# A change to a kernel

A Trainium2 kernel in Tile. Each change is traced through the code before it is run; then its result is given, and at the end why.

## The inputs

From the reference program:

~~~python
D_MODEL = 1024
BATCH = 1
SEQ = 512
DEPTH = 4
CTX_LEN = 256
GRID_W = 64
N_MIXERS = 3
WIDTH = D_MODEL
POOL_WINDOWS = (2, 4, 8, 16)
N_POOL_GROUPS = 4
POOL_GROUP = WIDTH // N_POOL_GROUPS
HEAD_DIM = 64
N_HEADS = WIDTH // HEAD_DIM
WIN_ROWS_MAX = 8
WIN_COLS = 16
CONV_WIDTH = 3
EPS = 1e-6
N_POOL_LAYERS = (DEPTH + 2) // 3
N_NA_LAYERS = (DEPTH + 1) // 3
N_CONV_LAYERS = DEPTH // 3
DEPTH_2 = 2
AXIS_DIM = HEAD_DIM // 2
ATTN_WIDTH = D_MODEL // 2
N_Q_HEADS = ATTN_WIDTH // HEAD_DIM
N_KV_HEADS = N_Q_HEADS // 4
KV_WIDTH = N_KV_HEADS * HEAD_DIM
FOURIER_WIDTH = D_MODEL // 4
FOURIER_GROUP = 64
N_FOURIER_GROUPS = FOURIER_WIDTH // FOURIER_GROUP
GMLP_WIDTH = D_MODEL // 4
GMLP_HEAD = 64
N_GMLP_HEADS = GMLP_WIDTH // GMLP_HEAD
CHUNK = 128
Q_BLOCK = 128
MIX_WIDTH = ATTN_WIDTH + FOURIER_WIDTH + GMLP_WIDTH
IN_WIDTH = ATTN_WIDTH + 2 * KV_WIDTH + FOURIER_WIDTH + 2 * GMLP_WIDTH
D_FF = 4 * D_MODEL
ROPE_THETA = 10000.0
_drawn_inputs = setup_inputs
def setup_inputs(seed=0):
    out = dict(first_inputs(seed))
    for name, value in second_inputs(seed + 1).items():
        if name != "x":
            out[name + "_2"] = value
    return out
def setup_inputs(seed=0):
    import zlib
    import numpy as np
    out = dict(_drawn_inputs(seed))
    spreads = {}
    factors = {'ctx': 2.821,
     'norm_g': 4.098,
     'ada_b': 3.607,
     'na_rpb': 8.0,
     'conv_db': 8.0,
     'final_g': 2.781,
     'ctx_2': 5.621,
     'norm1_g_2': 8.0,
     'norm2_g_2': 4.55,
     'q_norm_g_2': 8.0,
     'k_norm_g_2': 8.0,
     'gmlp_v_g_2': 8.0,
     'b_spatial_2': 8.0}
    for name, (base, spread) in spreads.items():
        noise = np.random.default_rng([zlib.crc32(name.encode()), seed]).standard_normal(out[name].shape)
        drawn = base * np.exp(spread * noise) if base else spread * noise
        out[name] = __import__('jax').numpy.asarray(drawn.astype(out[name].dtype))
    for name, factor in factors.items():
        out[name] = (out[name] * factor).astype(out[name].dtype)
    return out
~~~

## The kernel

This version passes the check below. Parts that the changes do not touch are left out, as marked.

~~~python
import numpy as np
import concourse.bacc as bacc
import concourse.bass as bass
import concourse.tile as tile
# ... lines 5 to 10 stand in the diff
D = 1024
SX = 512
SC = 256
EPS = 1e-6
NEG = -3e38
PCOL = {}
# ... lines 17 to 40 stand in the diff
RTOT = RB + 29312
class Kern:
    def __init__(self, tc, I, out, dbg=None, stop=None):
        self.tc, self.nc, self.I, self.out, self.dbg, self.stop = tc, tc.nc, I, out, dbg, stop
# ... lines 45 to 48 left out
        self.locked = set()
        self.smc = 0
    def s(self, off, n):
        assert off + n <= FTOT
        return self.A[:, off:off + n]
    def r(self, off, n):
        assert off + n <= RTOT
        return self.B[:, off:off + n]
    def small(self, n):
        if self.smc + n > NSMALL:
            self.smc = 0
        a = self.A[:, SMALL + self.smc:SMALL + self.smc + n]
        self.smc += n
# ... lines 62 to 70 stand in the diff
                best = (t, b)
        b = best[1]
        self.clock += 1
# ... lines 74 to 76 left out
    def ps(self, n=1):
        b = self.banks(n)
        return self.P[:, b * 512:(b + n) * 512]
# ... lines 80 to 83 left out
    def par(self, name, i=0, n=1):
        o = PAR + PCOL[name] + i
        return self.A[:, o:o + n]
    def raw(self):
        self.rc += 1
        return self.s(WR + self.rc % NW * 1024, 1024)
    def wload(self, src):
# ... lines 91 to 94 left out
        raw = self.raw()[:, 0:n]
# ... lines 96 to 101 left out
    def mm3(self, ps, wh, wl, pairs, first, last):
        mm = self.nc.tensor.matmul
# ... lines 104 to 109 left out
    def proj(self, src, act, rngs, korder=range(8)):
        h, lo = self.wload(src)
        nb = (rngs[-1][1] + 511) // 512
        ps = self.ps(nb)
        korder = list(korder)
        for i, k in enumerate(korder):
            ah, al = act[k]
# ... lines 117 to 135 stand in the diff
            nc.scalar.activation(out=acc[:, lo:hi], in_=src, func=AF.Square)
            return
        nc.scalar.activation(out=tmp[:, lo:hi], in_=src, func=AF.Square)
# ... lines 139 to 149 stand in the diff
        r, t = self.small(n), self.small(n)
        nc.vector.tensor_scalar(out=v, in0=src, scalar1=scale, scalar2=eps, op0=ALU.mult, op1=ALU.add)
        nc.scalar.activation(out=r, in_=v, func=AF.Sqrt)
        nc.vector.reciprocal(r, r)
        nc.vector.tensor_tensor(out=t, in0=r, in1=r, op=ALU.mult)
        nc.vector.tensor_tensor(out=t, in0=t, in1=v, op=ALU.mult)
# ... lines 156 to 173 stand in the diff
        self.touch(b, nb)
    def gains(self, name, i, slot, sc):
        nc = self.nc
        self.gc = (getattr(self, "gc", -1) + 1) % 4
        g = self.s(GT + self.gc * 16, 16).rearrange("p (k c) -> p k c", c=2)
        nc.vector.scalar_tensor_tensor(
            out=g, in0=self.mod(slot)[:, sc:sc + 8, :], scalar=1.0,
            in1=self.par(name, i, 8).unsqueeze(2).to_broadcast([128, 8, 2]), op0=ALU.add, op1=ALU.mult)
        return g
    def modulated(self, k, src, R, lo, hi, G, sh, cond, h, perm=False, sub=True):
        nc = self.nc
        hh, hl = h[k]
        t = self.s(FB + k % 2 * 768 + lo, hi - lo)
        if perm:
            nc.vector.scalar_tensor_tensor(
                out=t.rearrange("p (c r) -> p r c", r=8), in0=src.rearrange("p (r c) -> p r c", r=8),
                scalar=G[:, k, cond:cond + 1], in1=R[:, lo:hi].rearrange("p (r c) -> p r c", r=8),
                op0=ALU.mult, op1=ALU.mult)
        else:
            nc.vector.scalar_tensor_tensor(out=t, in0=src, scalar=G[:, k, cond:cond + 1], in1=R[:, lo:hi],
                                           op0=ALU.mult, op1=ALU.mult)
        s = self.mod(sh[0])[:, sh[1] + k, cond:cond + 1]
        nc.scalar.activation(out=hh[:, lo:hi], in_=t, func=AF.Identity, bias=s)
        nc.vector.scalar_tensor_tensor(out=hl[:, lo:hi], in0=t, scalar=s, in1=hh.bitcast(F32)[:, lo:hi],
                                       op0=ALU.add, op1=ALU.subtract)
    def pairs(self, base, n, width):
        return [(self.r(base + 2 * i * width, width), self.r(base + (2 * i + 1) * width, width))
                for i in range(n)]
    def X(self, k):
        return self.s(XB + k * SX, SX)
    def C(self, k):
        return self.s(CB + k * SC, SC)
    def scratch(self):
        b = FTOT - 3 * 768
        return self.s(b, 768), self.s(b + 768, 768), self.s(b + 1536, 768)
    def finish_norm(self, T, G, sh, hw=768, perm=False, nx=True):
        acc, t0, t1 = self.scratch()
# ... lines 211 to 217 stand in the diff
            if T > 512:
                self.modulated(k, self.C(k), R, 512, 768, G, sh, 1, h)
        self.unlock(b, nb)
        return h
    def square_all(self, k, T):
        acc, t0, t1 = self.scratch()
        t = (t0, t1)[k % 2]
        nc = self.nc
        if k == 0:
            nc.scalar.activation(out=acc[:, 0:512], in_=self.X(k), func=AF.Square)
            if T > 512:
                nc.scalar.activation(out=acc[:, 512:768], in_=self.C(k), func=AF.Square)
            return
        nc.scalar.activation(out=t[:, 0:512], in_=self.X(k), func=AF.Square)
        if T > 512:
            nc.scalar.activation(out=t[:, 512:768], in_=self.C(k), func=AF.Square)
        eng = nc.vector if k == 7 else nc.gpsimd
        eng.tensor_tensor(out=acc[:, 0:T], in0=acc[:, 0:T], in1=t[:, 0:T], op=ALU.add)
    def residual(self, k, ps, slot, gt, T):
        nc = self.nc
        m = self.mod(slot)
        nc.vector.scalar_tensor_tensor(out=self.X(k), in0=ps[:, 0:512], scalar=m[:, gt + k, 0:1], in1=self.X(k),
                                       op0=ALU.mult, op1=ALU.add)
# ... lines 241 to 254 stand in the diff
        base += 2 * PW
        sg = [self.s(base + i * 768, 768) for i in range(2)]
        end = 8 + 512 + 16 + 256 + 8 if T > 512 else 528
        for u in ub:
            nc.gpsimd.memset(u[:, 0:8], 0.0)
            nc.gpsimd.memset(u[:, 520:536 if T > 512 else 528], 0.0)
            if T > 512:
# ... lines 262 to 264 left out
        for gi in order:
            w = 2 << gi
            for e in range(2):
# ... lines 268 to 273 left out
                src, a, half = u, 0, 1
                for lv in range(gi + 1):
# ... lines 276 to 280 left out
                    else:
                        q = 1 << (lv - 1)
                        lo, hi = lo + q, hi - q
                        nc.gpsimd.tensor_tensor(out=dst[:, lo:hi], in0=src[:, lo - q:hi - q],
                                                in1=src[:, lo + q:hi + q], op=ALU.add)
                    src = dst
                ed = self.s(EDGE + gi * 16, 16).rearrange("p (a b) -> p a b", b=8)
# ... lines 288 to 294 stand in the diff
            sgs = []
            for e in range(2):
                t = 2 * gi + e
# ... lines 298 to 300 left out
                nc.scalar.activation(out=g[:, 0:T], in_=ps[:, 0:T], func=AF.Silu)
                sgs.append(g)
            wh, wl = self.wload(I["pool_grp"][j, gi])
            for e in range(2):
                t = 2 * gi + e
                ps = self.ps(len(rn))
                for kk in range(2):
                    o = kk * 256 + e * 128
                    dh, dl = d[kk]
                    prs = [(ps[:, a:b], dh[:, a + z:b + z], dl[:, a + z:b + z])
# ... lines 311 to 334 stand in the diff
        Qb = [(self.r(base + 2 * i * 576, 576), self.r(base + (2 * i + 1) * 576, 576)) for i in range(NQ)]
        base += NQ * 2 * 576
        Kb = [self.r(base + i * 768, 768) for i in range(NQ)]
        base += NQ * 768
        Vb = [self.r(base + i * 512, 512).rearrange("p (h x) -> p h x", h=4) for i in range(6)]
        base += 6 * 512
        ptb = base
# ... lines 342 to 351 left out
        for pr in range(8):
            if pr % 2 == 0:
                g = pr // 2
                w = [self.wload(I["na_v"][g, q]) for q in range(2)]
                for t in range(6):
                    ps = self.ps(1)[:, 0:256]
                    for k in range(8):
                        wh, wl = [x[:, (k % 4) * 256:(k % 4) * 256 + 256] for x in w[k // 4]]
                        ah, al = [x[:, t * 128:(t + 1) * 128] for x in h[k]]
                        mm = nc.tensor.matmul
# ... lines 362 to 369 left out
            QK = []
            for e in range(2):
                qh, ql = Qb[(hc + e) % NQ]
                src = ps[64 * e:64 * e + 64, 0:512]
# ... lines 374 to 380 left out
            for e in range(2):
                kb = Kb[(hc + e) % NQ]
                src = ps[64 * e:64 * e + 64, 0:768]
                nc.scalar.activation(out=kb[0:64, :], in_=src, func=AF.Copy)
                nc.vector.tensor_tensor(out=kb[64:128, :], in0=src, in1=kb.bitcast(F32)[0:64, :], op=ALU.subtract)
            for e in range(2):
# ... lines 387 to 393 left out
                for b in range(4):
# ... lines 395 to 402 left out
                    mm = nc.tensor.matmul
# ... lines 404 to 410 left out
                    bias = bt[:, 0:3:2, :] if b < 3 else bt[:, 1:3, :]
# ... lines 412 to 434 left out
                for kt in range(4):
                    bs = slice(0, 4, 3) if kt == 0 else slice(kt - 1, kt + 1)
                    for pt in (pth, ptl):
                        ops.append((pv[:, bs, :], Vb[kt][:, hq, :], pt[:, kt % 2, bs, :]))
                for i, (o, l, r) in enumerate(ops):
                    nc.tensor.matmul(o, lhsT=l, rhs=r, start=i == 0, stop=i == len(ops) - 1)
                tmp = Pb[pc % NP]
                pc += 1
                rs = slice(64 * e, 64 * e + 64)
# ... lines 444 to 450 stand in the diff
        md = self.mod(slot)
        for n in range(8):
            ps = self.proj(I["na_out"][n], m, [rx])
            xv = self.X(n).rearrange("p (r c) -> p c r", r=8)
            for a, b, c0, c1 in ((0, 448, 8, 64), (448, 512, 0, 8)):
                nc.vector.scalar_tensor_tensor(out=xv[:, c0:c1, :], in0=ps[:, a:b].rearrange("p (c r) -> p c r", r=8),
# ... lines 457 to 463 stand in the diff
        base = FB
        cgb = [self.s(base + i * 512, 512) for i in range(2)]
        cvb = [self.s(base + 1024 + i * 516, 516) for i in range(2)]
        tb = [self.s(base + 2056 + i * 512, 512) for i in range(2)]
        sgb = [self.s(base + 3080 + i * 512, 512) for i in range(2)]
        for cv in cvb:
            nc.gpsimd.memset(cv[:, 0:1], 0.0)
            nc.gpsimd.memset(cv[:, 513:514], 0.0)
        for j in range(8):
            cg, cv, t, sg = cgb[j % 2], cvb[j % 2], tb[j % 2], sgb[j % 2]
            ps = self.proj(I["conv_in"][8 + j], h, rn)
            nc.scalar.activation(out=cg, in_=ps, func=AF.Copy)
            ps = self.proj(I["conv_in"][16 + j], h, rn)
            nc.vector.tensor_tensor(out=cv[:, 1:513], in0=ps, in1=cg, op=ALU.mult)
            nc.scalar.activation(out=t, in_=cv[:, 0:512], func=AF.Identity, scale=self.par("conv_dw", j),
                                 bias=self.par("conv_db", j))
            for tap in (1, 2):
                nc.vector.scalar_tensor_tensor(out=t, in0=cv[:, tap:tap + 512], scalar=self.par("conv_dw", 8 * tap + j),
                                               in1=t, op0=ALU.mult, op1=ALU.add)
            ps = self.proj(I["conv_in"][24 + j], h, rn)
            nc.scalar.activation(out=sg, in_=ps, func=AF.Silu)
            ps = self.proj(I["conv_in"][j], h, rn)
# ... lines 486 to 498 stand in the diff
        rn = [(0, 512)] + ([(512, 768)] if full else [])
        nt = T // 128
        mixb = RB + 16 * 768
        mixFG = self.pairs(mixb, 4, 768)
        rw = mixb + 8 * 768
        fb = self.pairs(rw, 2, 768)
        ABb = rw + 4 * 768
        AB = [(self.r(ABb + 2 * i * 512, 512), self.r(ABb + (2 * i + 1) * 512, 512)) for i in range(6)]
        vhb = self.pairs(rw, 6, 256)
# ... lines 508 to 519 stand in the diff
        wh, wl = self.wload(I["dft64"])
        for t in range(nt):
            ps = self.ps(1)
            for i in range(2):
                fh, fl = [x[:, t * 128:(t + 1) * 128] for x in fb[i]]
                o = ps[:, i * 256:(i + 1) * 256]
                mm(o, lhsT=fh, rhs=wh, start=True, stop=False)
# ... lines 527 to 529 left out
        def dft(name, tiles, n, lo):
            po = [self.ps(1) for _ in range(2)]
            for q, t in enumerate(tiles):
                wh, wl = self.wload(I[name][q])
                for i in range(2):
                    for s in range(2):
# ... lines 536 to 538 left out
                        mm(o, lhsT=ah, rhs=rh, start=q == 0 and s == 0, stop=False)
                        mm(o, lhsT=ah, rhs=rl, start=False, stop=False)
                        mm(o, lhsT=al, rhs=rh, start=False, stop=q == len(tiles) - 1 and s == 1)
            for i in range(2):
                self.split(mixFG[i][0][:, lo:lo + n], mixFG[i][1][:, lo:lo + n], po[i][:, 0:n])
# ... lines 544 to 550 stand in the diff
            pss = [self.ps(1) for _ in range(ntile)]
            for kb in range(4):
                wh, wl = self.wload(I["mix_t"][l, q, kb])
                for t in range(ntile):
                    n = 512 if (full or t < 4) else 256
                    for kk in range(2):
                        k = 2 * kb + kk
                        ah, al = [x[:, t * 128:(t + 1) * 128] for x in h[k]]
                        rh, rl = [x[:, kk * 512:kk * 512 + n] for x in (wh, wl)]
                        o = pss[t][:, 0:n]
                        mm(o, lhsT=ah, rhs=rh, start=k == 0, stop=False)
                        mm(o, lhsT=ah, rhs=rl, start=False, stop=False)
# ... lines 563 to 569 stand in the diff
        for t in range(6):
            if t < nt:
                nc.scalar.activation(out=QK[t][:, 0:256], in_=pss[t][:, 256:512], func=AF.Gelu_apprx_tanh)
            vv = pss[t][:, 128:256].rearrange("p (h x) -> p h x", h=2)
            nc.scalar.activation(out=VS[t][:, :, 0:64], in_=vv, func=AF.Copy)
            nc.vector.tensor_tensor(out=VS[t][:, :, 64:128], in0=vv, in1=VS[t].bitcast(F32)[:, :, 0:64],
# ... lines 576 to 580 left out
        for t in range(nt):
            tmp = QK[t][:, 256:512]
# ... lines 583 to 592 left out
        for hp in range(2):
            for c2 in range(nt // 2):
# ... lines 595 to 604 left out
                for e in range(2):
                    rs = slice(64 * e, 64 * e + 64)
                    nc.vector.tensor_tensor(out=mlt[rs], in0=pv[rs, :, e, :],
                                            in1=bs[rs, hp:hp + 1, :].to_broadcast([64, 2, 128]), op=ALU.add)
                u = ug[hp][:, c2 * 256:(c2 + 1) * 256]
# ... lines 610 to 619 stand in the diff
        ssq = self.small(60)
        nhead = [10] * 4 + [10 if full else 2] * 2
        for t in range(6):
            nh = nhead[t]
            v = QK[t][:, 640 - 64 * nh:640]
            tmp = wk_t[t % 2][:, 0:64 * nh]
# ... lines 626 to 634 left out
        ident = self.s(IDENT, 128)
        for t in range(6):
            nh = nhead[t]
            q0 = 10 - nh
            v = QK[t][:, 64 * q0:640]
            v3 = v.rearrange("p (h x) -> p h x", x=64)
# ... lines 641 to 651 stand in the diff
                for s in range(2):
                    for y in range(2):
# ... lines 654 to 660 stand in the diff
            if nh == 10:
                qv = v3[:, 0:8, :]
                nc.scalar.activation(out=QS[:, :, 0, :], in_=qv, func=AF.Copy)
                nc.vector.tensor_tensor(out=QS[:, :, 1, :], in0=qv, in1=QS.bitcast(F32)[:, :, 0, :], op=ALU.subtract)
            kv = v3[:, nh - 2:nh, :].unsqueeze(2).to_broadcast([128, 2, 2, 64])
# ... lines 666 to 695 left out
        for pr in range(4):
            for e in range(2):
# ... lines 698 to 701 left out
                for q0 in ((0, 256, 512) if full else (0, 256)):
# ... lines 703 to 708 left out
                    for b in range(2):
# ... lines 710 to 725 left out
                        nc.scalar.activation(out=p, in_=ps[:, 0:nk], func=AF.Exp, bias=st[:, 1:2],
                                             accum_out=st[:, 2:3])
# ... lines 728 to 738 left out
                    for i, kt in enumerate(kts):
                        mm(po, lhsT=VS[kt][:, kv, :], rhs=pth[:, i, :], start=i == 0, stop=False)
                    for i, kt in enumerate(kts):
                        mm(po, lhsT=VS[kt][:, kv, :], rhs=ptl[:, i, :], start=False, stop=i == len(kts) - 1)
                    tmp = fold[hc % 2]
                    nc.scalar.activation(out=tmp[rs, :], in_=po[64:128, :], func=AF.Copy)
# ... lines 745 to 757 stand in the diff
        tb = [self.s(FB + i * 768, 768) for i in range(4)]
        for c in range(4):
            for n in range(8):
                ps = self.proj(I["mlp1"][l, 8 * c + n], h, rn)
                t, t2 = tb[n % 2], tb[2 + n % 2]
                nc.scalar.activation(out=t[:, 0:T], in_=ps[:, 0:T], func=AF.Relu)
# ... lines 764 to 771 stand in the diff
                if c == 3:
                    after(n)
# ... lines 774 to 780 left out
    def run(self):
        nc, tc, I = self.nc, self.tc, self.I
        self.A = self.sb.tile([128, FTOT], F32, name="arena")
        self.B = self.sb.tile([128, RTOT], F32R, name="operands")
        self.P = self.pp.tile([128, 8 * 512], F32, name="psum")
        for off, name in ((PAR, "params"), (IDENT, "ident"), (SEL, "sel"), (EDGE, "edge")):
            nc.sync.dma_start(self.s(off, I[name].shape[1]), I[name])
        nc.vector.memset(self.s(ONES, 128), 1.0)
# ... lines 789 to 830 stand in the diff
            x = self.X(n)
# ... lines 832 to 838 stand in the diff
        nc.vector.tensor_tensor(out=rr[:, 0:4], in0=r1, in1=r1, op=ALU.mult)
        nc.vector.tensor_tensor(out=rr[:, 4:8], in0=s2, in1=rr[:, 0:4], op=ALU.mult)
        r2 = self.rsqrt(rr[:, 4:8], 4)
        nc.vector.tensor_tensor(out=r2, in0=r2, in1=r1, op=ALU.mult)
        for k in range(8):
            self.sumsq(k, self.C(k), acc, 512, 768, self.s(FTOT - 5 * 768, 768))
        rc = self.rsqrt(self.tok_sums(acc[:, 512:768], 2), 2)
# ... lines 846 to 899 stand in the diff
            tc.tile_pool(name="psum", bufs=1, space=bass.MemoryType.PSUM) as pp:
        kern.sb, kern.pp = sb, pp
        kern.run()
def feat(x):
    T = x.shape[0]
    return np.ascontiguousarray(x.T.reshape(8, 128, T).transpose(1, 0, 2).reshape(128, 8 * T))
def blocks(w):
    n = w.shape[1] // 128
    return np.ascontiguousarray(w.reshape(8, 128, n, 128).transpose(2, 1, 0, 3).reshape(n, 128, 1024))
def slabs(w, ncol, kper):
# ... lines 910 to 915 stand in the diff
    out = np.full((16, 128, 2, 256), NEG, np.float32)
    for case in range(2):
# ... lines 918 to 930 left out
        qq, kk = np.nonzero(ok)
        out[:, qq, case, kk] = rpb[:, dr[qq, kk], dc[qq, kk]]
    return np.ascontiguousarray(out.reshape(16, 128, 512))
def constants():
# ... lines 935 to 950 left out
    cs = np.concatenate([np.cos(ar), np.cos(ar), np.cos(ac), np.cos(ac)], 1)
# ... lines 952 to 967 left out
def layout(**a):
# ... lines 969 to 971 left out
    o["ctxT"] = feat(a["ctx"][0])
    o["ctx2T"] = feat(a["ctx_2"][0])
# ... lines 974 to 984 stand in the diff
    o["pool_out"] = np.stack([blocks(w) for w in a["pool_w_out"]])
    w = a["na_w_in"][0]
    o["na_q"], o["na_k"], o["na_g"] = blocks(w[:, 0:1024]), blocks(w[:, 1024:2048]), blocks(w[:, 3072:4096])
    o["na_v"] = slabs(w[:, 2048:3072], 256, 4)
    o["na_bias"] = na_bias(a["na_rpb"][0])
    o["na_out"] = blocks(a["na_w_out"][0])
    o["conv_in"] = blocks(a["conv_w_in"][0])
    o["conv_out"] = blocks(a["conv_w_out"][0])
# ... lines 993 to 1001 stand in the diff
    o["w_sp"] = np.ascontiguousarray(a["w_spatial_2"].transpose(0, 3, 1, 2).reshape(2, 128, 512))
    o["mix_out"] = np.stack([blocks(x) for x in a["w_out_2"]])
    o["mlp1"] = np.stack([blocks(x) for x in a["w_mlp1_2"]])
    o["mlp2"] = np.stack([np.stack([blocks(x[i * 1024:(i + 1) * 1024]) for i in range(4)]) for x in a["w_mlp2_2"]])
# ... lines 1006 to 1009 left out
    I = {n: nc.dram_tensor(n, v.shape, F32, kind="ExternalInput").ap() for n, v in arrays.items()}
# ... lines 1011 to 1016 left out
~~~

## The check

Each version is built for the chip and then run in the instruction-level simulator with its race detector on. The run must end, and the outputs must be finite and agree with the reference within bounds. A version can fail by a data race, a semaphore race, a deadlock, NaN or inf, wrong values, a read of memory that it has not written, or a refusal by the build. The simulator fills memory that was never written with NaN and refuses most reads of bytes that still belong to an earlier tile. Tile gives a tile its slot at its first write; tiles of one tag take their slots in the order in which the code first writes them, while other ready work may be reordered; a deadlock over slots is found when the kernel is built. The race detector takes semaphore waits and drains, with what follows from them, as order. Queue order serves between TensorE's matmuls and transposes, except in the row-tile case below; on another engine it does not order a compute instruction's write after an earlier compute instruction's read, whatever the distance. It also counts as data races, when nothing orders them, two engines on one PSUM bank and 32-partition quadrant, reads included; two matmuls from different row tiles of one tiling mode into one bank and quadrant; and two Pool instructions in which different Q7 cores both read or both write the same 16 partitions, the cores being counted from each operand's start partition. A wait on an engine's compute instruction covers its earlier compute instructions. Most reads of SBUF or PSUM bytes last written under another tensor's name are refused, padding included.

## Change 1, to the kernel above

~~~diff
--- before.py
+++ after.py
@@ -5,6 +5,7 @@
 from concourse import bass_utils, mybir
 F32 = mybir.dt.float32
 F32R = mybir.dt.float32r
+BF16 = mybir.dt.bfloat16
 AF = mybir.ActivationFunctionType
 ALU = mybir.AluOpType
 AX = mybir.AxisListType
@@ -17,24 +18,24 @@
 _n = 0
 for _name, _w in (
     ("norm_g", 32), ("final_g", 8), ("pool_scale", 16), ("conv_dw", 24), ("conv_db", 8),
-    ("norm1", 16), ("norm2", 16), ("c", 8), ("c_ctx", 8), ("c_2", 8), ("c_ctx_2", 8),
+    ("norm1", 16), ("norm2", 16), ("c", 8), ("c_ctx", 8),
     ("ada_b", 96), ("b_ada_2", 96),
 ):
     PCOL[_name] = _n
     _n += _w
 NPAR = _n
 IDENT, ONES, SEL, EDGE, PAR = 0, 128, 256, 260, 324
-CS = PAR + NPAR
-MOD = CS + 256
-GT = MOD + 192
+MOD = PAR + NPAR
+GT = MOD + 384
 SMALL = GT + 64
-XB = 1712
+XB = 1472
 CB = XB + 8 * SX
 WR = CB + 8 * SC
 NW = 3
-EVB = WR + NW * 1024
-FB = EVB + 512
-FTOT = FB + 6304
+ADS = WR + NW * 1024
+JUNK = ADS + 1024
+FB = JUNK + 256
+FTOT = FB + 5760
 NSMALL = XB - SMALL
 WH, WL = 0, NW * 1024
 RB = 2 * NW * 1024
@@ -62,9 +63,9 @@
         return a
     def banks(self, n):
         best = None
-        for b in range(0, 7, n):
+        for b in range(0, 8, n):
             w = range(b, b + n)
-            if b + n > 7 or any(i in self.locked for i in w):
+            if any(i in self.locked for i in w):
                 continue
             t = max(self.stamp[i] for i in w)
             if best is None or t < best[0]:
@@ -117,19 +118,81 @@
             self.mm3(ps, h[:, k * 128:(k + 1) * 128], lo[:, k * 128:(k + 1) * 128],
                      [(ps[:, a:b], ah[:, a:b], al[:, a:b]) for a, b in rngs],
                      i == 0, i == len(korder) - 1)
+        self.fill()
         return ps
     def split(self, h, lo, src):
         nc = self.nc
         nc.scalar.activation(out=h, in_=src, func=AF.Copy)
         nc.vector.tensor_tensor(out=lo, in0=src, in1=h.bitcast(F32), op=ALU.subtract)
-    def silu_c(self, a, b):
-        nc = self.nc
-        cs = self.s(CS, 256).rearrange("p (k m) -> p k m", m=32)
+    def mod(self, slot):
+        return self.s(MOD + (0, 48, 96, 144, 192, 288)[slot], 48 if slot < 4 else 96).rearrange(
+            "p (t c) -> p t c", c=2)
+    def ada_cond(self, half, conds):
+        nc = self.nc
+        for i, c in enumerate(conds):
+            v = self.s(ADS + i * 512, 512)
+            nc.sync.dma_start(v, self.I["cond"][c:c + 1, half * 512:(half + 1) * 512].to_broadcast([128, 512]))
+            nc.scalar.activation(out=v, in_=v, func=AF.Silu)
+    def ada(self, src, half, pair, slot, bias, off, nctx):
+        nc = self.nc
+        raw = self.raw()
+        nc.sync.dma_start(raw, src[half, pair])
+        m = self.mod(slot)
+        for e in range(2):
+            t = 2 * pair + e
+            w = raw[:, e * 512:(e + 1) * 512]
+            for c in reversed(range(2 if t < nctx else 1)):
+                o = w if c == 0 else self.s(JUNK, 256).bitcast(BF16)
+                init = self.par(bias, off + t) if half == 0 else m[:, t, c:c + 1]
+                nc.vector.tensor_tensor_reduce(out=o, in0=w, in1=self.s(ADS + c * 512, 512), scale=1.0, scalar=init,
+                                               op0=ALU.mult, op1=ALU.add, accum_out=m[:, t, c:c + 1])
+    def plan(self, layers, pairs=None, conds=(0, 1)):
+        for half in range(2):
+            self.queue.append(lambda half=half: self.ada_cond(half, conds))
+            for i, nctx in layers:
+                src, bias, off = (self.I["ada"][i], "ada_b", 24 * i) if i < 4 else \
+                    (self.I["ada2"][i - 4], "b_ada_2", 48 * (i - 4))
+                for p in (pairs or range(src.shape[1])):
+                    self.queue.append(lambda half=half, src=src, p=p, i=i, bias=bias, off=off, nctx=nctx:
+                                      self.ada(src, half, p, i, bias, off, nctx))
+    def fill(self, sites=1):
+        if self.sites > 0:
+            n = -(-len(self.queue) // self.sites)
+            self.sites -= 1
+            for _ in range(n):
+                self.queue.pop(0)()
+    def flush(self):
+        while self.queue:
+            self.queue.pop(0)()
+    def ada_first(self):
+        nc = self.nc
+        cs = self.s(ADS, 256).rearrange("p (k m) -> p k m", m=32)
         nc.vector.memset(cs, 0.0)
-        nc.scalar.activation(out=cs[:, :, 0:1], in_=self.par(a, 0, 8).unsqueeze(2), func=AF.Silu)
-        nc.scalar.activation(out=cs[:, :, 1:2], in_=self.par(b, 0, 8).unsqueeze(2), func=AF.Silu)
-    def mod(self, slot):
-        return self.s(MOD + slot * 96, 96).rearrange("p (t c) -> p t c", c=2)
+        for i, c in enumerate(("c", "c_ctx")):
+            nc.scalar.activation(out=cs[:, :, i:i + 1], in_=self.par(c, 0, 8).unsqueeze(2), func=AF.Silu)
+        m = self.mod(0)
+        for chunk in range(6):
+            pb = self.ps(1)
+            for q in range(4):
+                raw = self.raw()
+                nc.sync.dma_start(raw, self.I["ada_first"][chunk, q])
+                for kk in range(2):
+                    k = 2 * q + kk
+                    g = k % 4
+                    nc.tensor.matmul(pb[32 * g:32 * g + 32, :], lhsT=self.s(ADS + k * 32, 32),
+                                     rhs=raw[:, kk * 512:(kk + 1) * 512], start=k < 4, stop=k >= 4)
+            ev = self.s(ADS + 256 + chunk % 2 * 512, 512)
+            nc.vector.tensor_copy(ev, pb)
+            pt = self.ps(1)
+            for c in range(4):
+                nc.tensor.transpose(pt[:, c * 128:(c + 1) * 128], ev[:, c * 128:(c + 1) * 128], self.s(IDENT, 128))
+            t0 = (chunk * 2, chunk * 2 + 8) if chunk < 4 else (chunk * 4, chunk * 4 + 2)
+            for e in range(2):
+                mm = m[:, t0[e]:t0[e] + 2, :]
+                nc.vector.reduce_sum(out=mm, in_=pt[:, e * 256:(e + 1) * 256].rearrange(
+                    "p (t g x) -> p t x g", g=4, x=32)[:, :, 0:2, :], axis=AX.X)
+                nc.vector.tensor_tensor(out=mm, in0=mm, in1=self.par("ada_b", t0[e], 2).unsqueeze(2).to_broadcast(
+                    [128, 2, 2]), op=ALU.add)
     def sumsq(self, k, src, acc, lo, hi, tmp, last=8):
         nc = self.nc
         if k == 0:
@@ -139,11 +202,13 @@
         eng = nc.vector if k == 7 else nc.gpsimd
         eng.tensor_tensor(out=acc[:, lo:hi], in0=acc[:, lo:hi], in1=tmp[:, lo:hi], op=ALU.add)
     def tok_sums(self, acc, nt):
-        ps = self.ps(1)
+        nc = self.nc
+        ps = self.ps((nt + 3) // 4)
         for i in range(nt):
-            self.nc.tensor.matmul(ps[:, i:i + 1], lhsT=acc[:, i * 128:(i + 1) * 128],
-                                  rhs=self.s(ONES, 1), start=True, stop=True)
-        return ps[:, 0:nt]
+            nc.tensor.transpose(ps[:, i * 128:(i + 1) * 128], acc[:, i * 128:(i + 1) * 128], self.s(IDENT, 128))
+        v = self.small(nt)
+        nc.vector.reduce_sum(out=v, in_=ps[:, 0:nt * 128].rearrange("p (t f) -> p t f", f=128), axis=AX.X)
+        return v
     def rsqrt(self, src, n, scale=1.0 / D, eps=EPS):
         nc = self.nc
         v = self.small(n)
@@ -156,18 +221,14 @@
         nc.vector.tensor_scalar(out=t, in0=t, scalar1=-0.5, scalar2=1.5, op0=ALU.mult, op1=ALU.add)
         nc.vector.tensor_tensor(out=r, in0=r, in1=t, op=ALU.mult)
         return r
-    def bcast_tok(self, r, nt, tmp):
-        nc = self.nc
-        dg = tmp[:, 0:nt * 128].rearrange("p (t n) -> p t n", n=128)
-        nc.vector.tensor_tensor(out=dg, in0=self.s(IDENT, 128).unsqueeze(1).to_broadcast([128, nt, 128]),
-                                in1=r.unsqueeze(2).to_broadcast([128, nt, 128]), op=ALU.mult)
+    def bcast_tok(self, r, nt):
         nb = (nt + 3) // 4
         b = self.banks(nb)
         self.locked |= set(range(b, b + nb))
         ps = self.P[:, b * 512:(b + nb) * 512]
-        for a in range(0, nt * 128, 512):
-            e = min(a + 512, nt * 128)
-            nc.tensor.matmul(ps[:, a:e], lhsT=self.s(ONES, 128), rhs=tmp[:, a:e], start=True, stop=True)
+        for i in range(nt):
+            self.nc.tensor.transpose(ps[:, i * 128:(i + 1) * 128], r[:, i:i + 1].to_broadcast([128, 128]),
+                                     self.s(IDENT, 128))
         return ps, b, nb
     def unlock(self, b, nb):
         self.locked -= set(range(b, b + nb))
@@ -211,7 +272,7 @@
         nt = T // 128
         sums = self.tok_sums(acc, nt)
         r = self.rsqrt(sums, nt)
-        R, b, nb = self.bcast_tok(r, nt, t0)
+        R, b, nb = self.bcast_tok(r, nt)
         h = self.pairs(RB, 8, hw)
         for k in range(8):
             self.modulated(k, self.X(k), R, 0, 512, G, sh, 0, h, perm)
@@ -241,14 +302,13 @@
         if T > 512:
             nc.vector.scalar_tensor_tensor(out=self.C(k), in0=ps[:, 512:768], scalar=m[:, gt + k, 1:2],
                                            in1=self.C(k), op0=ALU.mult, op1=ALU.add)
-    def pool_layer(self, j, h, T, slot, fill, after):
+    def pool_layer(self, j, h, T, slot, after):
         nc, I = self.nc, self.I
         rn = [(0, 512)] + ([(512, 768)] if T > 512 else [])
         m = self.pairs(RB + 16 * 768, 8, 768)
         d = self.pairs(RB + 32 * 768, 2, 784)
         PW = 800
-        tt = [self.s(FB + i * 784, 784) for i in range(2)]
-        base = FB + 2 * 784
+        base = FB
         ub = [self.s(base + i * PW, PW) for i in range(2)]
         base += 2 * PW
         sb = [self.s(base + i * PW, PW) for i in range(2)]
@@ -288,7 +348,7 @@
                 for s0, L in [(8, 512)] + ([(536, 256)] if T > 512 else []):
                     v = src[:, s0:s0 + L].rearrange("p (a b) -> p a b", b=8)[:, 0:L // 8:L // 8 - 1, :]
                     nc.gpsimd.tensor_tensor(out=v, in0=v, in1=ed, op=ALU.mult)
-                dl = tt[e][:, 0:end - 16]
+                dl = src[:, 8:end - 8]
                 nc.vector.scalar_tensor_tensor(out=dl, in0=src[:, 8:end - 8], scalar=1.0 / w, in1=u[:, 8:end - 8],
                                                op0=ALU.mult, op1=ALU.subtract)
                 self.split(d[e][0][:, 0:end - 16], d[e][1][:, 0:end - 16], dl)
@@ -311,24 +371,23 @@
                            for (a, b), z in zip(rn, (0, 16))]
                     self.mm3(ps, wh[:, o:o + 128], wl[:, o:o + 128], prs, kk == 0, kk == 1)
                 mh, ml = m[t]
-                nc.vector.scalar_tensor_tensor(out=tt[e][:, 0:T], in0=ps[:, 0:T],
+                nc.vector.scalar_tensor_tensor(out=sgs[e][:, 0:T], in0=ps[:, 0:T],
                                                scalar=self.par("pool_scale", j * 8 + t), in1=sgs[e][:, 0:T],
                                                op0=ALU.mult, op1=ALU.mult)
-                self.split(mh[:, 0:T], ml[:, 0:T], tt[e][:, 0:T])
-            fill()
+                self.split(mh[:, 0:T], ml[:, 0:T], sgs[e][:, 0:T])
         korder = [2 * gi + e for gi in order for e in range(2)]
         for n in range(8):
             ps = self.proj(I["pool_out"][j, n], m, rn, korder)
             self.residual(n, ps, slot, 16, T)
             after(n)
-    def na_layer(self, h, slot, fill, after):
+    def na_layer(self, h, slot, after):
         nc, I = self.nc, self.I
         rx, rc = (0, 512), (512, 768)
         msg = [self.s(CB + i * 512, 512) for i in range(4)] + [self.s(FB + i * 512, 512) for i in range(4)]
         base = FB + 2048
         bb = [self.s(base + i * 768, 768).rearrange("p (v k) -> p v k", v=3) for i in range(2)]
         base += 2 * 768
-        NP = 5
+        NP = 4
         Pb = [self.s(base + i * 512, 512) for i in range(NP)]
         NQ = 3
         base = RB + 16 * 768
@@ -444,7 +503,6 @@
                 nc.scalar.activation(out=tmp[rs, :], in_=po[64:128, :], func=AF.Copy)
                 nc.vector.tensor_tensor(out=tmp[rs, :], in0=po[0:64, :], in1=tmp[rs, :], op=ALU.add)
                 nc.gpsimd.tensor_tensor(out=msg[pr][rs, :], in0=msg[pr][rs, :], in1=tmp[rs, :], op=ALU.mult)
-            fill()
         m = self.pairs(ptb, 8, 512)
         for k in range(8):
             self.split(m[k][0], m[k][1], msg[k])
@@ -457,7 +515,7 @@
                                                scalar=md[:, 16 + n, 0:1], in1=xv[:, c0:c1, :],
                                                op0=ALU.mult, op1=ALU.add)
             after(n)
-    def conv_layer(self, h, slot, fill, after):
+    def conv_layer(self, h, slot, after):
         nc, I = self.nc, self.I
         rn = [(0, 512)]
         m = self.pairs(RB + 16 * 768, 8, 512)
@@ -486,13 +544,11 @@
             nc.vector.tensor_tensor(out=t, in0=ps, in1=t, op=ALU.mult)
             nc.gpsimd.tensor_tensor(out=sg, in0=t, in1=sg, op=ALU.mult)
             self.split(m[j][0], m[j][1], sg)
-            if j % 2:
-                fill()
         for n in range(8):
             ps = self.proj(I["conv_out"][n], m, rn)
             self.residual(n, ps, slot, 16, 512)
             after(n)
-    def mix_layer(self, l, h, full, slot, fill, after):
+    def mix_layer(self, l, h, full, slot, after):
         nc, I = self.nc, self.I
         mm = nc.tensor.matmul
         T = 768 if full else 512
@@ -508,12 +564,12 @@
         QK = [self.s(FB + i * 640, 640) for i in range(6)]
         fw = FB + 6 * 640
         ug = [self.s(fw + i * 768, 768) for i in range(2)]
-        vg = self.s(fw + 1536, 256)
-        bs = self.s(fw + 1792, 256).rearrange("p (h q) -> p h q", h=2)
+        vg = self.s(ADS, 256)
+        bs = self.s(ADS + 256, 256).rearrange("p (h q) -> p h q", h=2)
         wk_t = [self.s(fw + i * 640, 640) for i in range(2)]
-        qkg = self.s(fw + 1280, 640)
-        ropef = self.s(fw + 1920, 512)
-        rope = ropef.rearrange("p (t c d) -> p t c d", t=4, c=2)
+        qkg = self.s(fw + 1280, 128)
+        rope16 = self.s(fw + 1408, 512)
+        rope = rope16.rearrange("p (t c d) -> p t c d", t=4, c=2)
         for i in range(2):
             ps = self.proj(I["mix_f"][l, i], h, rn)
             self.split(fb[i][0][:, 0:T], fb[i][1][:, 0:T], ps[:, 0:T])
@@ -544,7 +600,6 @@
         dft("dft512", range(4), 512, 0)
         if full:
             dft("dft256", range(4, 6), 256, 512)
-        fill()
         vsb = rw + 9216
         VS = [self.r(vsb + i * 256, 256).rearrange("p (h x) -> p h x", h=2) for i in range(6)]
         def slab(q, ntile):
@@ -563,7 +618,7 @@
                         mm(o, lhsT=al, rhs=rh, start=False, stop=k == 7)
             return pss
         nc.sync.dma_start(vg, I["gmlp_g"][l])
-        nc.sync.dma_start(self.s(fw + 1792, 256), I["b_sp"][l])
+        nc.sync.dma_start(self.s(ADS + 256, 256), I["b_sp"][l])
         nc.vector.tensor_scalar(out=vg, in0=vg, scalar1=8.0, scalar2=None, op0=ALU.mult)
         pss = slab(0, 6)
         ssg = self.small(24)
@@ -610,10 +665,9 @@
                 nc.gpsimd.tensor_tensor(out=u, in0=u, in1=QK[2 * c2 + hp][:, 256:512], op=ALU.mult)
             mh, ml = mixFG[2 + hp]
             self.split(mh[:, 0:T], ml[:, 0:T], ug[hp][:, 0:T])
-        fill()
         nc.sync.dma_start(qkg, I["qk_g"][l])
-        nc.sync.dma_start(ropef, I["rope"])
-        nc.vector.tensor_scalar(out=qkg[:, 512:640], in0=qkg[:, 512:640], scalar1=8.0, scalar2=None, op0=ALU.mult)
+        nc.sync.dma_start(rope16, I["rope"])
+        nc.vector.tensor_scalar(out=qkg[:, 64:128], in0=qkg[:, 64:128], scalar1=8.0, scalar2=None, op0=ALU.mult)
         pss = slab(1, nt)
         for t in range(nt):
             nc.scalar.activation(out=QK[t][:, 0:512], in_=pss[t], func=AF.Copy)
@@ -641,11 +695,13 @@
             nc.vector.tensor_tensor(out=v3, in0=v3,
                                     in1=rq[:, 10 * t + q0:10 * t + 10].unsqueeze(2).to_broadcast([128, nh, 64]),
                                     op=ALU.mult)
-            nc.gpsimd.tensor_tensor(out=v, in0=v, in1=qkg[:, 64 * q0:640], op=ALU.mult)
+            for a, b, g in ((q0, 8, 0), (8, 10, 64)):
+                if a < b:
+                    vv = v3[:, a - q0:b - q0, :]
+                    nc.gpsimd.tensor_tensor(out=vv, in0=vv, in1=qkg[:, g:g + 64].unsqueeze(1).to_broadcast(
+                        [128, b - a, 64]), op=ALU.mult)
             if t < 4:
-                a, b = wk_t[0], wk_t[1]
-                nc.gpsimd.tensor_tensor(out=a.rearrange("p (h x) -> p h x", x=64), in0=v3,
-                                        in1=rope[:, t, 0:1, :].to_broadcast([128, 10, 64]), op=ALU.mult)
+                b = wk_t[t % 2]
                 v4 = v.rearrange("p (h y s x) -> p h y s x", y=2, s=2, x=16)
                 b4 = b.rearrange("p (h y s x) -> p h y s x", y=2, s=2, x=16)
                 sn = rope[:, t, 1, :].rearrange("p (y s x) -> p y s x", y=2, s=2)
@@ -654,7 +710,9 @@
                         nc.vector.tensor_tensor(out=b4[:, :, y, s, :], in0=v4[:, :, y, 1 - s, :],
                                                 in1=sn[:, y, s, :].unsqueeze(1).to_broadcast([128, 10, 16]),
                                                 op=ALU.mult)
-                nc.vector.tensor_tensor(out=v, in0=a, in1=b, op=ALU.add)
+                nc.gpsimd.tensor_tensor(out=v3, in0=v3, in1=rope[:, t, 0:1, :].to_broadcast([128, 10, 64]),
+                                        op=ALU.mult)
+                nc.vector.tensor_tensor(out=v, in0=v, in1=b, op=ALU.add)
             qs = qsb + t % 2 * 1536
             QS = self.r(qs, 1024).rearrange("p (h s x) -> p h s x", s=2, x=64)
             KS = self.r(qs + 1024, 512).rearrange("p (s h d x) -> p s h d x", s=2, h=2, d=2)
@@ -745,13 +803,12 @@
                     nc.vector.tensor_tensor(out=of[pr % 2][rs, q0:q0 + 256], in0=po[0:64, :], in1=tmp[rs, :],
                                             op=ALU.add)
             self.split(mixA[pr][0][:, 0:T], mixA[pr][1][:, 0:T], of[pr % 2][:, 0:T])
-        fill()
         act = mixA + mixFG
         for n in range(8):
             ps = self.proj(I["mix_out"][l, n], act, rn, [4, 5, 6, 7, 0, 1, 2, 3])
             self.residual(n, ps, slot, 16, T)
             after(n)
-    def mlp(self, l, h, T, slot, fill, after):
+    def mlp(self, l, h, T, slot, after):
         nc, I = self.nc, self.I
         rn = [(0, 512)] + ([(512, 768)] if T > 512 else [])
         hid = self.pairs(RB + 16 * 768, 8, 768)
@@ -764,8 +821,6 @@
                 hh, hl = hid[n]
                 nc.gpsimd.tensor_tensor(out=t2[:, 0:T], in0=t[:, 0:T], in1=t[:, 0:T], op=ALU.mult)
                 self.split(hh[:, 0:T], hl[:, 0:T], t2[:, 0:T])
-                if n % 4 == 3:
-                    fill()
             for n in range(8):
                 ps = self.proj(I["mlp2"][l, c, n], hid, rn)
                 self.residual(n, ps, slot, 40, T)
@@ -789,42 +844,36 @@
         for k in range(0, 8, 2):
             nc.sync.dma_start(self.s(XB + k * SX, 2 * SX), I["xT"][:, k * SX:(k + 2) * SX])
         nc.sync.dma_start(self.s(CB, 8 * SC), I["ctxT"])
-        self.silu_c("c", "c_ctx")
         self.queue = []
-        def fill(n=99):
-            for _ in range(n):
-                if self.queue:
-                    self.queue.pop(0)()
-        def ada_plan(i):
-            if i < 4:
-                for c in range(6):
-                    self.queue.append(lambda c=c: self.ada_b(I["ada"][i], c, i % 2, "ada_b", 24 * i))
-            else:
-                for c in range(12):
-                    self.queue.append(lambda c=c: self.ada_b(I["ada2"][i - 4], c, i % 2, "b_ada_2", 48 * (i - 4)))
-        ada_plan(0)
-        fill()
+        self.sites = 0
+        self.ada_first()
         for k in range(8):
             self.square_all(k, 768)
         h = self.finish_norm(768, self.gains("norm_g", 0, 0, 8), (0, 0))
-        ada_plan(1)
-        self.pool_layer(0, h, 768, 0, lambda: fill(2), lambda n: self.square_all(n, 768))
+        self.plan([(1, 16)], conds=(0, 1))
+        self.sites = 22
+        self.pool_layer(0, h, 768, 0, lambda n: self.square_all(n, 768))
         if self.checkpoint("L0"):
             return
         h = self.finish_norm(768, self.gains("norm_g", 8, 1, 8), (1, 0), perm=True)
-        ada_plan(2)
-        self.na_layer(h, 1, lambda: fill(1), lambda n: self.square_all(n, 512))
+        self.flush()
+        self.plan([(2, 0), (3, 0)], conds=(0,))
+        self.sites = 28
+        self.na_layer(h, 1, lambda n: self.square_all(n, 512))
         if self.checkpoint("L1"):
             return
         nc.sync.dma_start(self.s(CB, 8 * SC), I["ctx2T"])
-        h = self.finish_norm(512, self.gains("norm_g", 16, 0, 8), (0, 0))
-        ada_plan(3)
-        self.conv_layer(h, 0, lambda: fill(2), lambda n: self.square_all(n, 512))
+        h = self.finish_norm(512, self.gains("norm_g", 16, 2, 8), (2, 0))
+        self.flush()
+        self.plan([(4, 48)], range(12), conds=(2, 3))
+        self.sites = 38
+        self.conv_layer(h, 2, lambda n: self.square_all(n, 512))
         if self.checkpoint("L2"):
             return
-        h = self.finish_norm(512, self.gains("norm_g", 24, 1, 8), (1, 0))
-        self.silu_c("c_2", "c_ctx_2")
-        ada_plan(4)
+        h = self.finish_norm(512, self.gains("norm_g", 24, 3, 8), (3, 0))
+        self.flush()
+        self.plan([(4, 48)], range(12, 24), conds=(2, 3))
+        self.sites = 24
         acc, t0, t1 = self.scratch()
         acc2 = self.s(FTOT - 4 * 768, 768)
         def after3(n):
@@ -832,7 +881,8 @@
             self.sumsq(n, x, acc, 0, 512, t0)
             nc.scalar.activation(out=x, in_=x, func=AF.Copy, scale=self.par("final_g", n))
             self.sumsq(n, x, acc2, 0, 512, t1)
-        self.pool_layer(1, h, 512, 1, lambda: fill(3), after3)
+        self.pool_layer(1, h, 512, 3, after3)
+        self.flush()
         r1 = self.rsqrt(self.tok_sums(acc, 4), 4)
         s2 = self.tok_sums(acc2, 4)
         rr = self.small(8)
@@ -846,54 +896,36 @@
         r6 = self.small(6)
         nc.vector.tensor_copy(r6[:, 0:4], r2)
         nc.vector.tensor_copy(r6[:, 4:6], rc)
-        R, b, nb = self.bcast_tok(r6, 6, t0)
-        R1, b1, nb1 = self.bcast_tok(r1, 4, t1)
+        R, b, nb = self.bcast_tok(r6, 6)
+        R1, b1, nb1 = self.bcast_tok(r1, 4)
         h = self.pairs(RB, 8, 768)
-        G = self.gains("norm1", 0, 0, 8)
+        G = self.gains("norm1", 0, 4, 8)
         for k in range(8):
-            self.modulated(k, self.X(k), R, 0, 512, G, (0, 0), 0, h)
-            self.modulated(k, self.C(k), R, 512, 768, G, (0, 0), 1, h)
+            self.modulated(k, self.X(k), R, 0, 512, G, (4, 0), 0, h)
+            self.modulated(k, self.C(k), R, 512, 768, G, (4, 0), 1, h)
         for k in range(8):
             nc.vector.tensor_tensor(out=self.X(k), in0=self.X(k), in1=R1[:, 0:512], op=ALU.mult)
         self.unlock(b, nb)
         self.unlock(b1, nb1)
         if self.checkpoint("L3"):
             return
-        self.mix_layer(0, h, True, 0, lambda: fill(2), lambda n: self.square_all(n, 768))
+        self.mix_layer(0, h, True, 4, lambda n: self.square_all(n, 768))
         if self.checkpoint("M0"):
             return
-        h = self.finish_norm(768, self.gains("norm2", 0, 0, 32), (0, 24))
-        ada_plan(5)
-        self.mlp(0, h, 768, 0, lambda: fill(2), lambda n: self.square_all(n, 768))
+        h = self.finish_norm(768, self.gains("norm2", 0, 4, 32), (4, 24))
+        self.plan([(5, 16)], conds=(2, 3))
+        self.sites = 56
+        self.mlp(0, h, 768, 4, lambda n: self.square_all(n, 768))
         if self.checkpoint("L4"):
             return
-        h = self.finish_norm(768, self.gains("norm1", 8, 1, 8), (1, 0))
-        self.mix_layer(1, h, False, 1, lambda: fill(2), lambda n: self.square_all(n, 512))
+        self.flush()
+        h = self.finish_norm(768, self.gains("norm1", 8, 5, 8), (5, 0))
+        self.mix_layer(1, h, False, 5, lambda n: self.square_all(n, 512))
         if self.checkpoint("M1"):
             return
-        h = self.finish_norm(512, self.gains("norm2", 8, 1, 32), (1, 24))
-        self.mlp(1, h, 512, 1, lambda: fill(2), lambda n: nc.sync.dma_start(
+        h = self.finish_norm(512, self.gains("norm2", 8, 5, 32), (5, 24))
+        self.mlp(1, h, 512, 5, lambda n: nc.sync.dma_start(
             self.out[:, n * SX:(n + 1) * SX], self.X(n)))
-    def ada_b(self, src, chunk, slot, bias, off):
-        nc = self.nc
-        b7 = self.P[:, 7 * 512:8 * 512]
-        for q in range(4):
-            raw = self.raw()
-            nc.sync.dma_start(raw, src[chunk, q])
-            for kk in range(2):
-                k = 2 * q + kk
-                g = k % 4
-                nc.tensor.matmul(b7[32 * g:32 * g + 32, :], lhsT=self.s(CS + k * 32, 32),
-                                 rhs=raw[:, kk * 512:(kk + 1) * 512], start=k < 4, stop=k >= 4)
-        ev = self.s(EVB, 512)
-        nc.vector.tensor_copy(ev, b7)
-        for c in range(4):
-            nc.tensor.matmul(b7[:, c * 2:c * 2 + 2], lhsT=ev[:, c * 128:(c + 1) * 128],
-                             rhs=self.s(SEL, 2), start=True, stop=True)
-        m = self.mod(slot)[:, chunk * 4:chunk * 4 + 4, :]
-        nc.vector.tensor_tensor(
-            out=m, in0=b7[:, 0:8].rearrange("p (t c) -> p t c", c=2),
-            in1=self.par(bias, off + chunk * 4, 4).unsqueeze(2).to_broadcast([128, 4, 2]), op=ALU.add)
 def build(tc, I, out, dbg=None, stop=None):
     kern = Kern(tc, I, out, dbg, stop)
     with tc.tile_pool(name="arena", bufs=1) as sb, \
@@ -910,6 +942,9 @@
     n = w.shape[1] // ncol
     return np.ascontiguousarray(
         w.reshape(8 // kper, kper, 128, n, ncol).transpose(3, 0, 2, 1, 4).reshape(n, 8 // kper, 128, kper * ncol))
+def turned(w):
+    n = w.shape[1] // 256
+    return np.ascontiguousarray(w.T.reshape(n, 2, 128, 2, 512).transpose(3, 0, 2, 1, 4).reshape(2, n, 128, 1024))
 def cols(v):
     return np.ascontiguousarray(v.reshape(-1, 128).T)
 def na_bias(rpb):
@@ -974,11 +1009,15 @@
     par = {
         "norm_g": a["norm_g"], "final_g": a["final_g"], "pool_scale": a["pool_scale"], "conv_dw": a["conv_dw"],
         "conv_db": a["conv_db"], "norm1": a["norm1_g_2"], "norm2": a["norm2_g_2"], "c": a["c"], "c_ctx": a["c_ctx"],
-        "c_2": a["c_2"], "c_ctx_2": a["c_ctx_2"], "ada_b": a["ada_b"], "b_ada_2": a["b_ada_2"],
+        "ada_b": a["ada_b"], "b_ada_2": a["b_ada_2"],
     }
     o["params"] = np.ascontiguousarray(np.concatenate([cols(par[k]) for k in PCOL], 1))
-    o["ada"] = np.stack([slabs(w, 512, 2) for w in a["ada_w"]])
-    o["ada2"] = np.stack([slabs(w, 512, 2) for w in a["w_ada_2"]])
+    w = a["ada_w"][0]
+    o["ada_first"] = slabs(np.concatenate(
+        [w[:, j:j + 256] for i in range(4) for j in (256 * i, 1024 + 256 * i)] + [w[:, 2048:]], 1), 512, 2)
+    o["ada"] = np.stack([turned(w) for w in a["ada_w"]])
+    o["ada2"] = np.stack([turned(w) for w in a["w_ada_2"]])
+    o["cond"] = np.concatenate([a["c"], a["c_ctx"][None], a["c_2"], a["c_ctx_2"][None]])
     o["pool_in"] = np.stack([blocks(w) for w in a["pool_w_in"]])
     o["pool_grp"] = np.ascontiguousarray(
         a["pool_w_grp"].reshape(2, 4, 2, 128, 256).transpose(0, 1, 3, 2, 4).reshape(2, 4, 128, 512))
@@ -993,9 +1032,8 @@
     w = a["w_in_2"]
     o["mix_f"] = np.stack([blocks(x[:, 768:1280]) for x in w])
     o["mix_t"] = np.stack([slabs(np.concatenate([x[:, 512:768], x[:, 1280:1536], x[:, 0:512]], 1), 512, 2) for x in w])
-    o["qk_g"] = np.stack([
-        np.ascontiguousarray(np.broadcast_to(np.concatenate([np.tile(q, 8), np.tile(k, 2)])[None], (128, 640)))
-        for q, k in zip(a["q_norm_g_2"], a["k_norm_g_2"])])
+    qk = np.concatenate([a["q_norm_g_2"], a["k_norm_g_2"]], 1)
+    o["qk_g"] = np.ascontiguousarray(np.broadcast_to(qk[:, None, :], (2, 128, 128)))
     o["gmlp_g"] = np.ascontiguousarray(np.broadcast_to(a["gmlp_v_g_2"][:, None, :], (2, 128, 256)))
     o["b_sp"] = np.ascontiguousarray(
         np.repeat(a["b_spatial_2"].reshape(2, 2, 2, 128), 64, axis=2).transpose(0, 2, 1, 3).reshape(2, 128, 256))
~~~

### Trace

1. The hunks, in order.
 - BF16 name added; the arena map is redrawn (MOD grows to 384, CS and EVB go, ADS and JUNK come, FB area 5760).
 - `banks` now spans eight banks, and `proj` calls `fill`.
 - `silu_c` and `ada_b` are replaced by `ada_cond`, `ada`, `plan`, `fill`, `flush` and `ada_first`; `mod` gets six slots.
 - `tok_sums` and `bcast_tok` become transposes.
 - Pool: `tt` is dropped, and its results go in place into `src` and `sgs[e]`. NA: NP goes from 5 to 4. Conv and mlp: the fills are removed.
 - Mix: `vg` and `bs` move to ADS, `qkg` is 128 wide, and rope runs in place.
 - `run`: new slots, plans and site counts. Host: `turned`, `ada_first`, `cond`, `qk_g`.

2. Arena. NPAR = 32+8+16+24+8+16+16+8+8+96+96 = 328. MOD = 324+328 = 652, GT = 1036, SMALL = 1100, XB = 1472, so NSMALL = 372. CB = 5568, WR = 7616, ADS = 10688, JUNK = 11712, FB = 11968, FTOT = 17728. RTOT = 6144+29312 = 35456. The total is 53184×4 = 212736 bytes against about 208 KiB, so it fits; the old total was 212800.

3. FB users against 5760: pool 1600+1600+1536 = 4736; NA 2048+1536+4×512 = 5632; conv 4104; mlp 3072. In mix, `rope16` ends at 3840+1408+512 = 5760, exactly. Scratch starts at FB+3456; mlp's `tb` ends at FB+3072, below it, and the other layers' buffers are consumed before `after` runs. The mix attention buffers in lines 666 to 695 are left out. The printed ones fit.

4. Banks. Does `range(0, 8, n)` without the bound overrun? Printed callers ask for 1 or 2: for n=2 the last start is 6, for n=1 it is 7. The psum tile has 8×512 columns. The length of `self.stamp` stands in left-out lines.

5. `ada_first`. `cs` takes ADS..ADS+256; `ev` is at ADS+256 or ADS+768, ending at ADS+1280 = FB. Four column groups g=0..3 each take k=g with start and k=g+4 without, in disjoint quadrants, so the zero regions stay apart. After the transposes, column g*32+x of each block holds condition x; the reduction over g with x in 0:2 gives [128,2,2]. Chunk 0 goes to t=0,1 and 8,9; chunk 3 to 6,7 and 14,15; chunk 5 to 20..23. The host concatenation has the same order. Slot 0 is written in full, t 0..23, both columns.

6. `tok_sums` and `bcast_tok`. Transposing acc puts tokens on partitions, and the X sum gives [128, nt]; nt=6 takes two banks, with four blocks in the first. In `bcast_tok`, `r[:, i:i+1].to_broadcast([128, 128])` transposed puts r[f] at every partition. Operands are fp32 SBUF in, PSUM out, which TensorE may write. The values agree with the former ones.

7. `turned`: row n*256+e*128+p of w.T, input half h, lands at [h, n, p, e*512+x]. `ada` reads `raw[:, e*512:(e+1)*512]` with t = 2*pair+e. For c=1 the product goes to JUNK (256 words = 512 bf16); c=0 comes last and overwrites w, so the other column is done with w by then. Half 0 starts from the bias, half 1 from the stored column. The loads of ADS stand in the queue ahead of their half.

8. Do the queues drain before `gains` reads, given that `flush` comes after `finish_norm` for slots 1 to 3? Slot 1: 2+24 = 26 entries over 22 sites; first trip takes ceil(26/22) = 2. Pool has, with one projection per u and per gate, 16+8 = 24 sites, although the u projection line is left out. Slots 2 and 3: 2+48 = 50 entries over 28 sites; NA has 24+8 = 32 if q, k and g project once each. Conv has 8×4+8 = 40 ≥ 38. Pool 1 is followed by `flush` before slot 4 is read. Each `fill` pops at most the queue length. These close on the counts, save the left-out projections.

9. Is every byte that `gains` reads written? It reads `in0=self.mod(slot)[:, sc:sc + 8, :]`, both condition columns, whatever the layer uses. Writes come from `for c in reversed(range(2 if t < nctx else 1))`, so column 1 exists only for t < nctx.
 - Slot 1, `(1, 16)`: read t 8..15, both columns written.
 - Slot 2, `self.plan([(2, 0), (3, 0)], conds=(0,))`: nctx = 0, so `range(1)` for every t; only c=0 is written.
 - `self.gains("norm_g", 16, 2, 8)` then reads t 8..15 at c=0 and c=1. Slot 2 starts at MOD+96 = 748, so the c=1 words are 748+2t+1 = 765, 767, ..., 779.

10. Who else could have written word 765? Params cover 324..651. Slot 0 is 652..699, slot 1 is 700..747, and the small ring begins at 1100. The ONES memset covers 128..255. The printed start of `run` holds no memset of MOD, and no FB, ADS or raw range reaches below 1472. Nothing writes it before the conv layer's norm, so the vector instruction reads eight never-written words per partition, filled with NaN, on every schedule.

11. Does it matter that column 1 is unused? With T=512, `modulated` is called only with cond 0, so `g[:, k, 1]` does not reach the outputs. The read itself still happens. The old `ada_b` wrote both columns of each tile from the condition block, so this is new. The same recurs at slot 3 (`norm_g`, 24) and at `self.gains("norm2", 8, 5, 32)`, where slot 5 has nctx 16 and reads t 32..39 at c=1.

12. Remaining places. Pool: `dl = src[:, 8:end - 8]` has the same view as in0, width end-16, and the last `src` is an `sb` buffer, not u. Mix: `qkg` holds q at 0:64 and k at 64:128; nh=2 gives q0=8 and skips the q branch. The sine products read v into `b` before the cosine product overwrites v3. ADS serves `vg` and `bs` only after `flush`, so no pending `ada` reads it. NA with NP=4: four p tiles, then `tmp`; the b loop is partly left out, but Tile orders reuse.

13. Weighing. Layout, banks and the new arithmetic close in the printed lines. The certain fault is step 9: condition column 1 of slot 2 is read by `gains` though `nctx` = 0 left it unwritten, first met at the conv layer. The cause and first event is a read of unwritten memory. The forecast is failure by that read.

Verdict before the run: it reads memory that it has not written, or goes out of bounds (chance of passing: 17 in 100).

### Result

The version read memory that it had not written, or went out of bounds.

~~~text
RuntimeError: Attempt to read data for sbuf tensor arena_61 (id: 6) accessed memory that's partially uninitialized
~~~

## Trying a fix

Step 9 found it: the read of `arena_61` is partially uninitialized because `gains` takes slot 2's column 1, starting at word 765, which `nctx` = 0 never wrote. Step 11's two later reads share the slip. Narrowing all three to column 0 matches what those layers use.

~~~diff
--- before.py
+++ after.py
@@ -234,11 +234,11 @@
         self.locked -= set(range(b, b + nb))
         self.touch(b, nb)
-    def gains(self, name, i, slot, sc):
+    def gains(self, name, i, slot, sc, w=2):
         nc = self.nc
         self.gc = (getattr(self, "gc", -1) + 1) % 4
-        g = self.s(GT + self.gc * 16, 16).rearrange("p (k c) -> p k c", c=2)
+        g = self.s(GT + self.gc * 16, 16).rearrange("p (k c) -> p k c", c=2)[:, :, 0:w]
         nc.vector.scalar_tensor_tensor(
-            out=g, in0=self.mod(slot)[:, sc:sc + 8, :], scalar=1.0,
-            in1=self.par(name, i, 8).unsqueeze(2).to_broadcast([128, 8, 2]), op0=ALU.add, op1=ALU.mult)
+            out=g, in0=self.mod(slot)[:, sc:sc + 8, 0:w], scalar=1.0,
+            in1=self.par(name, i, 8).unsqueeze(2).to_broadcast([128, 8, w]), op0=ALU.add, op1=ALU.mult)
         return g
     def modulated(self, k, src, R, lo, hi, G, sh, cond, h, perm=False, sub=True):
@@ -864,5 +864,5 @@
             return
         nc.sync.dma_start(self.s(CB, 8 * SC), I["ctx2T"])
-        h = self.finish_norm(512, self.gains("norm_g", 16, 2, 8), (2, 0))
+        h = self.finish_norm(512, self.gains("norm_g", 16, 2, 8, 1), (2, 0))
         self.flush()
         self.plan([(4, 48)], range(12), conds=(2, 3))
@@ -871,5 +871,5 @@
         if self.checkpoint("L2"):
             return
-        h = self.finish_norm(512, self.gains("norm_g", 24, 3, 8), (3, 0))
+        h = self.finish_norm(512, self.gains("norm_g", 24, 3, 8, 1), (3, 0))
         self.flush()
         self.plan([(4, 48)], range(12, 24), conds=(2, 3))
@@ -924,5 +924,5 @@
         if self.checkpoint("M1"):
             return
-        h = self.finish_norm(512, self.gains("norm2", 8, 5, 32), (5, 24))
+        h = self.finish_norm(512, self.gains("norm2", 8, 5, 32, 1), (5, 24))
         self.mlp(1, h, 512, 5, lambda n: nc.sync.dma_start(
             self.out[:, n * SX:(n + 1) * SX], self.X(n)))
~~~

The three calls with T=512 now read and write condition column 0 alone, and `modulated` uses only that column there. The other calls keep both columns, which their plans write. No space or queue count moves. What remains is a fault hidden behind the stopped run: a site count resting on left-out projections, or wrong values from the new reduction or the in-place rope. The printed arithmetic closes, so a pass is more likely than not. Chance of passing: 77 in 100.

The patched version passed the check.

The pass confirms that the three narrowed `gains` calls cure the read under the check; the patched version was not run on a chip. The patch gives up nothing of the change and adds no order. No hunk was tested alone, so the slot 3 and slot 5 hunks rest on the printed code. In the forecast, "which their plans write" is false for slot 0: `ada_first` writes it.

## Why change 1 failed

The rule comes from the message and the stated check: a vector instruction may read only bytes already written, even where the value is never used. The old `ada_b` wrote both columns of every t, column 1 from the context condition, so the wide read was covered before the change. By the printed code the stray column reaches no output, so a chip would compute harmless garbage (not run).

The trace in hindsight. Step 9 decided it, and step 10 holds: it excluded any other writer. Recounted and agreeing: 328 parameter columns, 212736 bytes against about 208 KiB, 26 entries over 22 sites and 50 over 28. Steps 9 and 10 hold; step 11 also named slot 3 and the slot 5 read, and the patched version narrows both. Steps 3, 4, 8 and 12 rested partly on left-out lines: the mix attention buffers, the length of `self.stamp`, the NA and pool projection counts, `src` being an `sb` buffer, and the four p tiles. The patched version changes none of these, so its pass shows that none of them fails the check; it does not show that each reading is right.

To carry over. When a change computes only some columns of a shared table to save work, check every reader's slice against the columns written for that slot, even where the extra column's result is never used.
